# A change to a kernel

A Trainium2 kernel in raw Bass. Each change is traced through the code before it is run; then its result is given, and at the end why.

## The inputs

From the reference program:

~~~python
D_MODEL = 1024
BATCH = 1
SEQ = 1024
DEPTH = 1
DEC_BATCH = 8
DEC_SEQ = 4
PAST_LEN = 8192
PAGE_SIZE = 128
MIX_WIDTH = D_MODEL
CONV_CH = MIX_WIDTH // 2
CONV_K = 3
N_HEADS = 4
V_HEAD = (MIX_WIDTH - CONV_CH) // N_HEADS
QK_HEAD = V_HEAD // 2
ROT_DIM = QK_HEAD // 4
ROPE_THETA = 500000.0
D_FF = -(-8 * D_MODEL // (3 * 256)) * 256
Q_BLOCK = 128
N_MOD = 6
ALPHA = (2.0 * DEPTH) ** 0.25
BETA = (8.0 * DEPTH) ** -0.25
LN_EPS = 1e-5
SPLITS = (CONV_CH, CONV_CH, CONV_CH, N_HEADS * 2 * QK_HEAD, N_HEADS * 2 * QK_HEAD, N_HEADS * V_HEAD)
SPLIT_IDX = tuple(int(i) for i in np.cumsum(SPLITS)[:-1])
IN_WIDTH = sum(SPLITS)
kernel_name = 'hybrid_shortconv_diffattn_step'
~~~

The reference program's inputs, by name, type and shape:

~~~text
x_prompt: float32 [1, 1024, 1024]
x_sample: float32 [8, 4, 1024]
c_prompt: float32 [1, 1024]
c_sample: float32 [8, 1024]
cache_k: float32 [1, 640, 128, 4, 128]
cache_v: float32 [1, 640, 128, 4, 128]
state_conv: float32 [1, 8, 2, 512]
page_table: int32 [8, 64]
w_ada: float32 [1, 1024, 6144]
b_ada: float32 [1, 6144]
w_in: float32 [1, 1024, 3072]
conv_w: float32 [1, 3, 512]
lambda_q1: float32 [1, 64]
lambda_k1: float32 [1, 64]
lambda_q2: float32 [1, 64]
lambda_k2: float32 [1, 64]
subln_g: float32 [1, 128]
w_out: float32 [1, 1024, 1024]
ln1_g: float32 [1, 1024]
ln1_b: float32 [1, 1024]
w_gate: float32 [1, 1024, 2816]
w_up: float32 [1, 1024, 2816]
w_down: float32 [1, 2816, 1024]
ln2_g: float32 [1, 1024]
ln2_b: float32 [1, 1024]
~~~

## The kernel

This version passes the check below. Parts that the changes do not touch are left out, as marked.

~~~python
import math
from contextlib import ExitStack, contextmanager
import numpy as np
import concourse.bass as bass
from concourse import mybir
F32 = mybir.dt.float32
F32R = mybir.dt.float32r
I32 = mybir.dt.int32
ALU = mybir.AluOpType
ACT = mybir.ActivationFunctionType
AX_X = mybir.AxisListType.X
ds = bass.ds
P = 128
QUAD = 32
BANK = 512
ROPE_THETA = 500000.0
LN_EPS = 1e-5
MASKED = -1.0e30
class Shapes:
    def __init__(self, s):
        self.T, self.D = s["x_prompt"][1:]
        self.B, self.S = s["x_sample"][:2]
# ... lines 23 to 73 left out
def build(nc, z, io, const_at, n_const):
    T, D, B, S, H, HD, F = z.T, z.D, z.B, z.S, z.H, z.HD, z.F
    KC, NT, CH, NCH, NF, BS, AW, CC = z.KC, z.NT, z.CH, z.NCH, z.NF, z.BS, z.AW, z.CC
    QK = HD // 2
    SCORE_SCALE = QK ** -0.5
    WB = 256
    FT = WB // P
    GP, RING = 4, 4
    REVS = z.PAGES // (GP * RING)
    NEW0 = z.PAGES * QUAD
    SC = NEW0 + QUAD
    assert z.MODS * D // BANK == 2 * z.MODS
    NG = F // WB
    NB_IN, NB_OUT = z.IN // WB, D // WB
    lam_init = 0.8 - 0.6 * math.exp(-0.3 * 0)
    with ExitStack() as ctx:
        base = [16512]
        def place(name, shape, dt, at):
            return nc.alloc_sbuf_tensor_at(name, shape, dt, offset=at)
        def keep(name, shape, dt=F32):
            n = int(np.prod(shape[1:])) * 4
            at = base[0]
            base[0] += -(-n // 32) * 32
            return place(name, shape, dt, at)
        class Area:
            def __init__(self, at):
                self.at = at
            def __call__(self, name, shape, dt=F32):
                n = int(np.prod(shape[1:])) * 4
                t = place(name, shape, dt, self.at)
                self.at += -(-n // 32) * 32
                return t
        psum = ctx.enter_context(nc.psum_tensor("psum", [P, 8, BANK], F32))
        def sem(name):
            return ctx.enter_context(nc.semaphore(name))
        consts_at = base[0]
        consts = keep("consts", [P, n_const])
        C = lambda name: consts[:, const_at[name][0]:const_at[name][1]]
        ident = C("ident")
# ... lines 113 to 123 left out
        NEG_LAM, COEF = small[:, 6:7], small[:, 8:9]
# ... lines 125 to 202 left out
        h_s = place("h_s", [QUAD, WB], F32, y_s_at + 4 * WB)
        h_t_s_at = ar.at
        h_t_s = ar("h_t_s", [P, NF, QUAD])
# ... lines 206 to 224 left out
        q_store = nc.dram_tensor("q_store", (T, AW), F32, kind="Internal").ap()
        y_conv_store = nc.dram_tensor("y_conv_store", (CC, T), F32, kind="Internal").ap()
        u_ext = nc.dram_tensor("u_ext", (B, S + 2, CC), F32, kind="Internal").ap()
        h_store = nc.dram_tensor("h_store", (F, T), F32, kind="Internal").ap()
# ... lines 229 to 241 left out
        dve_step = sem("dve_step")
        consts_in, c_in, vectors_in, bias_in = sem("consts_in"), sem("c_in"), sem("vectors_in"), sem("bias_in")
        bias_zeroed, silu_zeroed, c_turned, silu_ready = (
            sem("bias_zeroed"), sem("silu_zeroed"), sem("c_turned"), sem("silu_ready"))
# ... lines 246 to 255 left out
        s_done, s_quads_free, s_folded, s_fold_free = (
            sem("s_done"), sem("s_quads_free"), sem("s_folded"), sem("s_fold_free"))
# ... lines 258 to 261 left out
            sem("s_conv_ready"), sem("s_roped"), sem("s_stored"), sem("u_ext_in"))
        q_wide_ready, q_all_done, q_all_kept = sem("q_wide_ready"), sem("q_all_done"), sem("q_all_kept")
        conv_s_in, v_in_rows, qk_in = sem("conv_s_in"), sem("v_in_rows"), sem("qk_in")
        y_conv_kept, y_conv_in, k_rows_turned, k_t_ready = (
            sem("y_conv_kept"), sem("y_conv_in"), sem("k_rows_turned"), sem("k_t_ready"))
        rows_turned, head_ready = sem("rows_turned"), sem("head_ready")
        scores_done, neg_max, score_banks_free = sem("scores_done"), sem("neg_max"), sem("score_banks_free")
        a_ready, a_turned, a_t_ready = sem("a_ready"), sem("a_turned"), sem("a_t_ready")
        pv_done, o_free = sem("pv_done"), sem("o_free")
        k_in = [sem(f"k_in{g}") for g in range(RING)]
        v_in = [sem(f"v_in{g}") for g in range(RING)]
        pages_in = sem("pages_in")
        k_free, v_free, scored, s_bank_free = sem("k_free"), sem("v_free"), sem("scored"), sem("s_bank_free")
        q_ready, new_scored, max_ready, max_turned = (
            sem("q_ready"), sem("new_scored"), sem("max_ready"), sem("max_turned"))
        max_spread, max_back, negmax_ready, exp_done = (
            sem("max_spread"), sem("max_back"), sem("negmax_ready"), sem("exp_done"))
        p_turned, p_by_act, p_by_dve = sem("p_turned"), sem("p_by_act"), sem("p_by_dve")
        o_scaled_ready, o_t_done, o_t_kept = (
            sem("o_scaled_ready"), sem("o_t_done"), sem("o_t_kept"))
        sq_ready, sq_root, o_normed, o_turned, o_hi_done, o_banks_free = (
            sem("sq_ready"), sem("sq_root"), sem("o_normed"), sem("o_turned"), sem("o_hi_done"), sem("o_banks_free"))
        ys_ready, o_aggregated = sem("ys_ready"), sem("o_aggregated")
        os_sq, os_mean, os_root, ys_turned = sem("os_sq"), sem("os_mean"), sem("os_root"), sem("ys_turned")
        y_hi_done, y_lo_done = sem("y_hi_done"), sem("y_lo_done")
        x1_in, ln_in, var_ready, root_ready, norm_ready, x1_ready, x1_scaled, moments_in, x1_odd_ready, xs_normed = (
            sem("x1_in"), sem("ln_in"), sem("var_ready"), sem("root_ready"), sem("norm_ready"), sem("x1_ready"),
            sem("x1_scaled"), sem("moments_in"), sem("x1_odd_ready"), sem("xs_normed"))
        gate_free, up_free, gs_taken, hs_ready, hs_turned, us_taken = (
            sem("gate_free"), sem("up_free"), sem("gs_taken"), sem("hs_ready"), sem("hs_turned"), sem("us_taken"))
        h_stored, x1_times_g = sem("h_stored"), sem("x1_times_g")
        h_in = [sem(f"h_in{j}") for j in range(NF // 2)]
        d_in = [sem(f"d_in{j}") for j in range(4)]
        d_hi_done, d_split, d_used, down_done, down_free = (
            sem("d_hi_done"), sem("d_split"), sem("d_used"), sem("down_done"), sem("down_free"))
        down_quads_in, down_folded, down_s_free = sem("down_quads_in"), sem("down_folded"), sem("down_s_free")
        y_ready, y_pool_ready, y_stored = sem("y_ready"), sem("y_pool_ready"), sem("y_stored")
        TILES = ([i for i in range(NT) if i % 4 in (0, 3)], [i for i in range(NT) if i % 4 in (1, 2)])
        assert 2 * H == B and NT == 2 * REVS and RING == 4 and REVS <= 4
        MISC, ROWS, OUT = 4, 5, 7
        down_bank = lambda par, pair: 0 if pair == DB - 1 else (1, 5)[par] + pair
        POOL_TILES = range(1, NT, 3)
        TPC = CH // P
        UNITS = NCH * KC
        PAIRS = NF // 2
        TB = min(4, NT)
        DB = NT // 2
        MIX0, FF0 = NB_IN, NB_IN + NB_OUT
        PART_ORDER = (0, 1, 3, 4, 2, 5)
        cols_of = "cchhbb"
        in_cols = [2 * CC, 2 * CC + WB, 0, WB, CC, CC + WB] + [3 * CC + WB * j for j in range(6)]
        def stage_end(eng, n):
            eng.drain().then_inc(stage_done, 1)
            eng.wait_ge(stage_done, 4 * n)
        def chain(eng, steps):
            count = [0, 0]
            def link(ins):
                count[1] += 1
                ins.then_inc(steps, 1)
                eng.wait_ge(steps, count[0] + count[1])
            @contextmanager
            def loop(turns, links):
                first = count[0] + count[1]
                with eng.Fori(0, turns) as i:
                    count[0], count[1] = first + i * links, 0
                    yield i
                    assert count[1] == links, (count[1], links)
                count[0], count[1] = first + turns * links, 0
            return link, loop
        def regroup(copy, j):
            got = psum[QUAD * j:QUAD * (j + 1), 0:REVS, :].rearrange("p r n -> p (r n)").rearrange(
                "p (g h a q) -> p g h a q", h=H, a=4, q=8)
            to = p_t[:].rearrange("p (g j) (h q) -> p g j h q", j=4, q=8)
            for a in range(4):
                last = copy(to[QUAD * a:QUAD * (a + 1), :, j], got[:, :, :, a, :])
            return last
        def rope(x1_, x2_, cos, sin, tmp, link, done):
            v = nc.vector
            v.tensor_tensor(tmp[0], x1_, cos, ALU.mult)
            v.tensor_tensor(tmp[1], x2_, sin, ALU.mult)
            v.tensor_tensor(tmp[2], x2_, cos, ALU.mult)
            link(v.tensor_tensor(tmp[3], x1_, sin, ALU.mult))
            v.tensor_tensor(x1_, tmp[0], tmp[1], ALU.subtract)
            v.tensor_tensor(x2_, tmp[2], tmp[3], ALU.add).then_inc(done, 1)
        block = ctx.enter_context(nc.Block())
        def load_pages(eng, par):
            def group(pages, ring, landed, free, b, r, g):
                for j in range(GP):
                    page = eng.value_load(page_row[0:1, ds((b * REVS + r) * (RING * GP) + (g * GP + j), 1)],
                                          min_val=0, max_val=z.POOL - 1)
                    if j == 0:
                        eng.wait_ge(free, (b * REVS + r) * RING + g + 1)
                    eng.dma_start(ring[:, g, j, :], pages[ds(page, 1)].rearrange("o p d -> p (o d)")
                                  ).then_inc(landed[g], 16)
            keys, values = (k_pages, k_ring, k_in, k_free), (v_pages, v_ring, v_in, v_free)
            with eng.Fori(0, REVS) as r:
                for g in range(par, RING, 2):
                    group(*keys, 0, r, g)
# ... lines 360 to 367 left out
        def fetch_head(eng, h):
            for rows, src in ((k_rows, k_out), (q_rows, q_store)):
                eng.dma_start(rows[:], src[:, ds(h * HD, HD)].rearrange("(t p) n -> p t n", p=P)).then_inc(qk_in, 16)
        @block.sync
        def _(sp):
            sp.dma_start(consts[:], io["consts"]).then_inc(consts_in, 16)
            sp.dma_start(c_rows[0:1, :], io["c_prompt"]).then_inc(c_in, 16)
            sp.dma_start(c_rows[1:1 + B, :], io["c_sample"]).then_inc(c_in, 16)
            def load_ada(s, n):
                sp.dma_start(ada_w[:, s], w_ada[:, :, ds(n * BANK, BANK)]).then_inc(ada_in[s], 16)
            load_ada(0, 2 * PART_ORDER[0])
            load_ada(1, 2 * PART_ORDER[0] + 1)
# ... lines 380 to 393 left out
            def load_w(n, w, col):
                if not isinstance(n, int) or n >= 2:
                    sp.wait_ge(s_folded, n - 1)
                s = n % 2
                sp.dma_start(w_raw[:, s], w[:, :, ds(col, WB)]).then_inc(w_in_sem[s], 16)
            for c in range(NCH):
                sp.dma_start(x_rows[:, c * TPC:(c + 1) * TPC, :], x_dram[c * CH:(c + 1) * CH, :].rearrange("(t p) d -> p t d", p=P)
# ... lines 401 to 405 left out
            def store_z(m):
                if m < 4:
                    sp.wait_ge(roped, m + 1)
                else:
                    sp.wait_ge(tm_free, TB + NT * (m + 1))
                to = (q_store, k_out, v_out)[m // 2]
                sp.dma_start(to[:, (m % 2) * WB:(m % 2 + 1) * WB].rearrange("(t p) n -> p t n", p=P),
                             z_rows[:, m % 2]).then_inc(z_stored[m % 2], 16)
            for n in range(2, NB_IN):
# ... lines 415 to 421 left out
                if n - 2 >= 6:
                    store_z(n - 8)
            sp.wait_ge(fm_free, 2 + 6 * FT)
            sp.dma_start(y_conv_store.rearrange("(f p) t -> p f t", p=P), y_conv[:]).then_inc(y_conv_kept, 16)
            store_z(4)
# ... lines 427 to 460 left out
            def load_ff(i, which):
                sp.wait_ge(s_folded, FF0 - 1 + which + 2 * i)
                sp.dma_start(w_raw[:, which], (w_gate, w_up)[which][:, :, ds(i * WB, WB)]).then_inc(w_in_sem[which], 16)
            sp.sem_inc(h_stored, 16)
            load_ff(0, 0)
            load_ff(0, 1)
            def store_h(i):
                sp.wait_ge(up_free, 2 + FT + i * FT)
                sp.dma_start(h_store[ds(i * WB, WB), :].rearrange("(f p) t -> p f t", p=P), h_out[:]).then_inc(h_stored, 16)
            with sp.Fori(0, NG - 1) as i:
                load_ff(i + 1, 0)
# ... lines 472 to 475 left out
            def load_d(nb, pp):
                if pp >= 4:
                    sp.wait_ge(d_used, nb * NF + 4 + 2 * (pp - 3))
                elif not isinstance(nb, int):
                    before = max(p for p in range(PAIRS) if p % 4 == pp)
                    sp.wait_ge(d_used, nb * NF - NF + 4 + 2 * (before + 1))
                sp.dma_start(d_raw[:, pp % 4], w_down[:, 2 * pp:2 * pp + 2, ds(nb * WB, WB)]).then_inc(d_in[pp % 4], 16)
            h_view = h_store.rearrange("(k p) t -> p k t", p=P)
            sp.wait_ge(h_stored, 16 * NG)
            for pp in range(PAIRS):
                if pp == PAIRS - 1:
                    sp.wait_ge(h_stored, 16 * (NG + 1))
                sp.dma_start(h_all[:, 2 * pp:2 * pp + 2, :], h_view[:, 2 * pp:2 * pp + 2, :]).then_inc(h_in[pp], 16)
                load_d(0, pp)
# ... lines 490 to 532 left out
        def _(pe):
            mm, turn = nc.tensor.matmul, nc.tensor.transpose
            pe.wait_ge(consts_in, 16)
            pe.wait_ge(c_in, 32)
            for k in range(KC):
# ... lines 538 to 540 left out
            def ada_fold(i):
# ... lines 542 to 550 left out
                for who, rows in (("pick_prompt", P), ("pick_sample", QUAD)):
                    for j in range(D // BANK):
                        pe.wait_ge(gates_kept, 1 + len(gate_folds))
                        mm(psum[0:rows, 5 + j, :], C(who), ada_out[:, part * D + j * BANK:part * D + (j + 1) * BANK],
                           start=True, stop=True).then_inc(gates_done, 1)
                        gate_folds.append(1)
            gate_folds = []
# ... lines 558 to 570 left out
            def turn_unit(rows, u, c, k):
                pe.wait_ge(x_banks_free, u + 1)
                for t in range(TPC):
                    last = turn(psum[:, u % 4, t * P:(t + 1) * P], rows[:, c * TPC + t, k * P:(k + 1) * P], ident)
                last.then_inc(x_turned, 1)
# ... lines 576 to 579 left out
            def turn_sample():
                for k in range(KC):
                    last = turn(psum[:, 4, k * QUAD:(k + 1) * QUAD], xs_rows[:, k * P:(k + 1) * P], ident[0:QUAD, 0:QUAD])
                last.then_inc(xs_turned, 1)
# ... lines 584 to 587 left out
            def sample_product(n, s):
                pe.wait_ge(w_lo_done, n + 1)
                pe.wait_ge(s_quads_free, n + 1)
                for k in range(KC):
                    q = QUAD * (k % 4)
                    last = mm(psum[q:q + QUAD, 4 + s, 0:WB], x_t_s[:, k, :], w_raw[:, s, k, :],
                              start=k < 4, stop=k >= KC - 4)
                last.then_inc(s_done, 1)
            def sample_fold(n, s, free, value):
                pe.wait_ge(s_quads_free, n + 3)
                pe.wait_ge(free, value)
                mm(psum[0:QUAD, 6 + s, 0:WB], C("quad_fold"), s_quads[:, s, :],
                   start=True, stop=True).then_inc(s_folded, 1)
            PARTS = ((w_hi, x_hi), (w_hi, x_lo), (w_lo, x_hi))
            def by_feature(s, ft):
                for k in range(KC):
                    for j, (w, x) in enumerate(PARTS):
                        for c in range(NCH):
                            last = mm(psum[:, 2 * ft + c, 0:CH], w[:, s, k, ft * P:(ft + 1) * P], x[:, k, c * CH:(c + 1) * CH],
                                      start=k == 0 and j == 0, stop=k == KC - 1 and j == 2)
                return last
            def by_token(s, t):
                for k in range(KC):
                    for j, (w, x) in enumerate(PARTS):
                        last = mm(psum[:, t % TB, 0:WB], x[:, k, t * P:(t + 1) * P], w[:, s, k, :],
                                  start=k == 0 and j == 0, stop=k == KC - 1 and j == 2)
                return last
            with pe.Fori(0, 3) as i:
                for s in range(2):
                    n = 2 * i + s
                    sample_product(n, s)
                    for ft in range(FT):
                        pe.wait_ge(fm_free, FT * n + ft + 1)
                        by_feature(s, ft).then_inc(fm_done, 1)
                    sample_fold(n, s, s_fold_free, n + 1)
            def token_blocks(first, count, tm_before):
                with pe.Fori(0, count // 2) as i:
                    for s in range(2):
                        n = first + 2 * i + s
                        sample_product(n, s)
                        for t in range(NT):
                            pe.wait_ge(tm_free, tm_before + (2 * i + s) * NT + t + 1)
                            by_token(s, t).then_inc(tm_done, 1)
                        sample_fold(n, s, s_fold_free, n + 1)
            pe.wait_ge(fm_free, 2 + 6 * FT)
            token_blocks(6, 6, 0)
            pe.wait_ge(q_wide_ready, 1)
# ... lines 635 to 640 left out
            def turn_head_keys(h):
                pe.wait_ge(qk_in, 32 * h + 32)
                pe.wait_ge(a_t_ready, h * NT + 1)
                for t in range(NT):
                    last = turn(psum[:, ROWS + t // 4, (t % 4) * P:(t % 4 + 1) * P], k_rows[:, t, :], ident)
                last.then_inc(k_rows_turned, 1)
            def turn_head_queries(h):
                pe.wait_ge(k_t_ready, h + 1)
                for t in range(NT):
                    last = turn(psum[:, ROWS + t // 4, (t % 4) * P:(t % 4 + 1) * P], q_rows[:, t, :], ident)
                last.then_inc(rows_turned, 1)
            def scores(n, i, c):
                pe.wait_ge(score_banks_free, 2 * n + c + 1)
                pe.wait_ge(a_t_ready, n + 1)
                for k0 in range(0, (i + 1) * P, BANK):
                    w = min(BANK, (i + 1) * P - k0)
                    last = mm(psum[:, ROWS + k0 // BANK, 0:w], q_zero[:, c, i * P:(i + 1) * P], k_t[:, k0:k0 + w],
                              start=True, stop=True)
                last.then_inc(scores_done, 1)
            def turn_rows(n, i):
                pe.wait_ge(a_ready, n + 2)
                for j in range(i + 1):
                    last = turn(psum[:, ROWS + j // 4, (j % 4) * P:(j % 4 + 1) * P], a_rows[:, j * P:(j + 1) * P], ident)
                last.then_inc(a_turned, 1)
            def weigh_rows(h, n, i):
                pe.wait_ge(a_t_ready, n + 2)
                pe.wait_ge(o_free, n + 1)
                for j in range(i + 1):
                    last = mm(psum[:, OUT, 0:P], a_t[:, j * P:(j + 1) * P],
                              v_rows[:, j, ds(h * HD, HD)], start=j == 0, stop=j == i)
                last.then_inc(pv_done, 1)
            def new_keys(b):
                pe.wait_ge(q_ready, b + 1)
                for h in range(H):
                    for d in range(4):
                        last = mm(psum[QUAD * h:QUAD * (h + 1), MISC, 416:416 + QUAD], q_blocks[:, h, d, :],
                                  k_new_t[:, h * HD + d * QUAD:h * HD + (d + 1) * QUAD], start=d == 0, stop=d == 3)
                last.then_inc(new_scored, 1)
            def key_group(b, r, g):
                n = (b * REVS + r) * RING + g
                pe.wait_ge(k_free, RING + 1 + n)
                pe.wait_ge(s_bank_free, n + 1)
                for h in range(H):
                    for d in range(4):
                        last = mm(psum[QUAD * h:QUAD * (h + 1), g % 2, 0:GP * QUAD], q_blocks[:, h, d, :],
                                  k_turned[:, g % 2, :, h * HD + d * QUAD:h * HD + (d + 1) * QUAD],
                                  start=d == 0, stop=d == 3)
                last.then_inc(scored, 1)
            def value_group(b, r, g, stop):
                pe.wait_ge(v_in[g], (b * REVS + r + 1) * (16 * GP))
                for j in range(GP):
                    for h in range(H):
                        last = mm(psum[QUAD * h:QUAD * (h + 1), 2, 0:P], p_t[:, (r * RING + g) * GP + j, :],
                                  v_ring[:, g, j, h * HD:(h + 1) * HD], start=False, stop=stop and j == GP - 1)
                last.then_inc(v_free, 1)
            def softmax(b, h=None):
                pe.wait_ge(max_ready, b + 1)
                pe.wait_ge(o_t_kept, b + 1)
                turn(psum[0:1, MISC, 0:P], dec[:, 0:1], ident).then_inc(max_turned, 1)
                pe.wait_ge(max_spread, b + 1)
                mm(psum[:, MISC, 256:257], max_row[0:1, 1, :], ident[0:1, 0:1], start=True, stop=True).then_inc(max_back, 1)
                if h is not None:
                    turn_head_keys(h)
# ... lines 704 to 710 left out
                mm(psum[:, MISC, 384:384 + REVS + 1], C("head_fold"), dec[:, 2:3 + REVS], start=True, stop=True)
                turn(psum[0:QUAD, MISC, P:2 * P], s_rows[:, NEW0:SC], ident).then_inc(p_turned, 1)
                pe.wait_ge(p_by_act, b + 1)
                pe.wait_ge(p_by_dve, b + 1)
                for h in range(H):
                    mm(psum[QUAD * h:QUAD * (h + 1), 2, 0:P], p_new[:], v_new[:, h * HD:(h + 1) * HD], start=True, stop=False)
            def by_query(b):
                pe.wait_ge(o_scaled_ready, b + 1)
                mm(psum[:, MISC, 448:448 + H * S], o_scaled[:], C("own_head"), start=True, stop=True).then_inc(o_t_done, 1)
            def step(b, h, half, first=False):
                if first:
                    turn_head_keys(h)
                    turn_head_queries(h)
# ... lines 724 to 729 left out
                for r in range(REVS):
                    n, i = b * REVS + r, TILES[half][r]
                    for g in range(RING):
# ... lines 733 to 736 left out
                        key_group(b, r, g)
                        if not first:
                            value_group(b - 1, r, g, (r, g) == (REVS - 1, RING - 1))
                    weigh_rows(h, n, i)
                if not first:
                    by_query(b - 1)
            step(0, 0, 0, first=True)
            with pe.Fori(0, H - 1) as i:
                step(2 * i + 1, i, 1)
                step(2 * i + 2, i + 1, 0)
            step(B - 1, H - 1, 1)
            softmax(B - 1)
            for r in range(REVS):
                for g in range(RING):
                    value_group(B - 1, r, g, (r, g) == (REVS - 1, RING - 1))
            by_query(B - 1)
            stage_end(pe, 3)
            for t in range(NT):
                pe.wait_ge(o_normed, t + 1)
                if t >= 4:
                    pe.wait_ge(o_banks_free, t - 3)
                for h in range(H):
                    last = turn(psum[:, t % 4, h * P:(h + 1) * P], o_rows[:, t, h * HD:(h + 1) * HD], ident)
                last.then_inc(o_turned, 1)
            pe.wait_ge(os_sq, 1)
            mm(psum[:, 4, 0:B * H * S], C("mean"), o_t_sq[:], start=True, stop=True).then_inc(os_mean, 1)
            for k in range(CC // P):
                last = turn(psum[:, 5, k * QUAD:(k + 1) * QUAD], y_s[:, k * P:(k + 1) * P], ident[0:QUAD, 0:QUAD])
            last.then_inc(ys_turned, 1)
            pe.wait_ge(o_banks_free, NT)
            pe.wait_ge(y_lo_done, 1)
            pe.wait_ge(ys_ready, 1)
            token_blocks(MIX0, NB_OUT, 6 * NT)
            for c in range(NCH):
                pe.wait_ge(x1_ready, (c + 1) * TPC // 2)
                pe.wait_ge(x1_odd_ready, (c + 1) * TPC // 2)
                for k in range(KC):
                    turn_unit(x1, UNITS + c * KC + k, c, k)
            pe.wait_ge(xs_normed, 1)
            turn_sample()
            pe.wait_ge(x_split, 2 + 2 * UNITS)
            pe.wait_ge(xs_ready, 2)
            with pe.Fori(0, NG) as i:
                for s in range(2):
                    n = FF0 + 2 * i + s
                    sample_product(n, s)
                    for ft in range(FT):
                        if s == 0:
                            pe.wait_ge(up_free, i * FT + ft + 1)
                        else:
                            pe.wait_ge(gate_free, i * FT + ft + 1)
                        by_feature(s, ft).then_inc(fm_done, 1)
                    sample_fold(n, s, (gs_taken, us_taken)[s], i + 1)
                pe.wait_ge(consts_in, 16)
                pe.wait_ge(hs_ready, i + 1)
                for ft in range(FT):
                    last = turn(psum[:, 7, WB + ft * QUAD:WB + (ft + 1) * QUAD], h_s[:, ft * P:(ft + 1) * P], ident[0:QUAD, 0:QUAD])
                last.then_inc(hs_turned, 1)
            stage_end(pe, 4)
            with pe.Fori(0, D // WB // 2) as i:
                for par in range(2):
                    nb = 2 * i + par
                    for k in range(NF):
                        pe.wait_ge(d_split, nb * NF + (k + 3))
                        s = (par * NF + k) % 4
                        for t in range(NT):
                            pair = t // 2
                            if k == 0 and t % 2 == 0:
                                pe.wait_ge(down_free, nb * DB + (DB + 1 if pair == DB - 1 else pair + 2))
                            for j, (x, w) in enumerate(((h_hi, d_hi), (h_hi, d_lo), (h_lo, d_hi))):
                                last = mm(psum[:, down_bank(par, pair), (t % 2) * WB:(t % 2 + 1) * WB],
                                          x[:, s, t * P:(t + 1) * P], w[:, s, :],
                                          start=k == 0 and j == 0 and t % 2 == 0, stop=k == NF - 1 and j == 2,
                                          skip_group_check=True)
                        if k == 0:
                            pe.wait_ge(down_quads_in, nb + 1)
                        q = QUAD * (k % 4)
                        last = mm(psum[q:q + QUAD, 4, 0:WB], h_t_s[:, k, :], d_raw[:, (k // 2) % 4, k % 2, :],
                                  start=k < 4, stop=k >= NF - 4)
                        last.then_inc(d_used, 1)
            pe.wait_ge(down_quads_in, 1 + D // WB)
            pe.wait_ge(down_free, 2 * DB + DB * (D // WB - 1))
            for j in range(D // BANK):
                last = mm(psum[0:QUAD, 1 + j, :], C("quad_fold"), down_quads[:, j * BANK:(j + 1) * BANK], start=True, stop=True)
            last.then_inc(down_folded, 1)
        @block.scalar
        def _(act):
            go, copy = nc.scalar.activation, nc.scalar.copy
# ... lines 825 to 838 left out
            def modulate(u, c, k, x, shift, scale):
                act.wait_ge(x_turned, u + 1)
                act.wait_ge(x_split, u + 1)
                go(x[:, u % 2, :], psum[:, u % 4, 0:CH], ACT.Identity, bias=mod_t[:, shift, k, 0:1],
                   scale=mod_t[:, scale, k, 0:1]).then_inc(x_banks_free, 1)
# ... lines 844 to 846 left out
            def w_high(n, s, fills):
                act.wait_ge(w_in_sem[s], 16 * fills)
                if not isinstance(n, int) or n >= 2:
                    act.wait_ge(s_folded, n - 1)
                copy(w_hi[:, s], w_raw[:, s]).then_inc(w_hi_done, 1)
            w_high(0, 0, 1)
            for n in range(NB_IN):
                if n + 1 < NB_IN:
                    w_high(n + 1, (n + 1) % 2, (n + 1) // 2 + 1)
                if n >= 6:
                    m = n - 6
                    if m == 0:
                        act.wait_ge(fm_free, 2 + 6 * FT)
                        act.wait_ge(conv_stored, 16 * (CC // P))
                    if m >= 2:
# ... lines 862 to 876 left out
            def exps(n, i, c):
                act.wait_ge(neg_max, 2 * n + c + 1)
                act.wait_ge(a_ready, n + 1)
                w = (i + 1) * P
                go(e_rows[:, c, 0:w], psum[:, ROWS:ROWS + 2, :].rearrange("p c n -> p (c n)")[:, 0:w], ACT.Exp,
                   bias=soft[:, 2 + c:3 + c], accum_out=soft[:, 4 + c:5 + c]).then_inc(score_banks_free, 1)
            def keep_turned(n, i):
                act.wait_ge(a_turned, n + 2)
                act.wait_ge(pv_done, n + 1)
                w = (i + 1) * P
                copy(a_t[:, 0:w], psum[:, ROWS:ROWS + 2, :].rearrange("p c n -> p (c n)")[:, 0:w]).then_inc(a_t_ready, 1)
            def take_scores(b, r, g):
                n = (b * REVS + r) * RING + g
                act.wait_ge(scored, 3 + n)
                copy(s_rows[:, (r * RING + g) * (GP * QUAD):(r * RING + g + 1) * (GP * QUAD)], psum[:, g % 2, 0:GP * QUAD]
                     ).then_inc(s_bank_free, 1)
            def softmax(b):
                act.wait_ge(negmax_ready, b + 1)
                for r in range(REVS + 1):
                    part = s_rows[:, r * BANK:(r + 1) * BANK] if r < REVS else s_rows[:, NEW0:SC]
                    go(part, part, ACT.Exp, bias=dec[:, 1:2], accum_out=dec[:, 2 + r:3 + r]).then_inc(exp_done, 1)
                act.wait_ge(p_turned, b + 1)
                for j in range(0, 2):
                    last = regroup(copy, j)
                last.then_inc(p_by_act, 1)
            def keep_output(b):
                act.wait_ge(o_t_done, b + 1)
                copy(o_t_all[:, ds(b, 1), :], psum[:, MISC, 448:448 + H * S].rearrange("p (o n) -> p o n", o=1)).then_inc(o_t_kept, 1)
            def step(b, h, half, first=False):
                if not first:
                    softmax(b - 1)
# ... lines 908 to 938 left out
            FILLS = NB_IN // 2
            for j in range(NB_OUT - 1):
                w_high(MIX0 + j + 1, (j + 1) % 2, FILLS + (j + 1) // 2 + 1)
            def roots(count):
                act.wait_ge(var_ready, count)
                var = rstd[:, 0:2 * NT].rearrange("p (t j) -> p t j", j=2)[:, :, 1]
                go(var, var, ACT.Sqrt, bias=eps_col[:])
                var = rstd[0:QUAD, 2 * NT + 1:2 * NT + 2]
                go(var, var, ACT.Sqrt, bias=eps_col[0:QUAD]).then_inc(root_ready, 1)
            def normalise(t, x, done):
                rows = x.shape[0]
                go(x, x, ACT.Identity, bias=rstd[0:rows, 48 + t:49 + t], scale=rstd[0:rows, 32 + t:33 + t]).then_inc(done, 1)
# ... lines 951 to 960 left out
            FILLS = (NB_IN + NB_OUT) // 2
            def gate_up(i, more):
                w_high(FF0 + 1 + 2 * i, 1, FILLS + 1 + i)
                act.wait_ge(x_split, 2 + 2 * UNITS)
                act.wait_ge(h_stored, 16 * i + 16)
                for ft in range(FT):
                    act.wait_ge(fm_done, 6 * FT + 2 * FT * i + ft + 1)
                    go(h_out[:, ft, :], psum[:, 2 * ft:2 * ft + NCH, 0:CH].rearrange("p c n -> p (c n)"), ACT.Silu).then_inc(gate_free, 1)
                act.wait_ge(s_folded, FF0 + 1 + 2 * i)
                act.wait_ge(us_taken, i + 1)
                go(gate_act_s[:], psum[0:QUAD, 6, 0:WB], ACT.Silu).then_inc(gs_taken, 1)
                if more:
                    w_high(FF0 + 2 + 2 * i, 0, FILLS + 2 + i)
# ... lines 974 to 996 left out
        def _(dve):
# ... lines 998 to 1013 left out
            link(v.tensor_scalar(NEG_LAM, small[:, 5:6], -lam_init, None, ALU.add))
            dve.wait_ge(consts_in, 16)
            link(v.tensor_scalar(small[:, 7:8], C("comp1"), NEG_LAM, None, ALU.mult))
            link(v.tensor_tensor(COEF, small[:, 7:8], C("comp0"), ALU.add))
# ... lines 1018 to 1039 left out
            def split(u, c, k, x):
                at = slice(c * CH, (c + 1) * CH)
                dve.wait_ge(x_banks_free, u + 5)
                v.tensor_copy(x_hi[:, k, at], x[:, u % 2, :]).then_inc(x_hi_done, 1)
                dve.wait_ge(x_hi_done, u + 1)
                v.tensor_tensor(x_lo[:, k, at], x[:, u % 2, :], x_hi[:, k, at], ALU.subtract).then_inc(x_split, 1)
            def modulate_sample(shift, scale):
                per_token = lambda m: mod_t[:, m, :, 1:1 + B].unsqueeze(3).to_broadcast([P, KC, B, S])
                out = x_t_s[:].rearrange("p k (b t) -> p k b t", t=S)
                link(v.tensor_tensor(out, psum[:, 4, 0:KC * QUAD].rearrange("p (k b t) -> p k b t", b=B, t=S), per_token(scale), ALU.mult))
                v.tensor_tensor(out, out, per_token(shift), ALU.add).then_inc(xs_ready, 1)
# ... lines 1051 to 1057 left out
            def w_low(n, s):
                dve.wait_ge(w_hi_done, n + 1)
                v.tensor_tensor(w_lo[:, s], w_raw[:, s], w_hi[:, s], ALU.subtract).then_inc(w_lo_done, 1)
            def take_quads(n, s):
                dve.wait_ge(s_done, n + 1)
                v.tensor_copy(s_quads[:, s, :], psum[:, 4 + s, 0:WB]).then_inc(s_quads_free, 1)
            w_low(0, 0)
            for n in range(NB_IN):
# ... lines 1066 to 1069 left out
                for ft in range(FT):
                    if n >= 6:
                        break
                    f = (n % 2) * FT + ft
                    dve.wait_ge(fm_done, FT * n + ft + 1)
                    got = psum[:, 2 * ft:2 * ft + NCH, 0:CH].rearrange("p c n -> p (c n)")
                    u = u_conv[:, f, 2:2 + T]
# ... lines 1077 to 1079 left out
                    elif cols_of[n] == "h":
                        v.tensor_tensor(u, got, u, ALU.mult).then_inc(fm_free, 1)
                        dve.wait_ge(fm_free, 3 + FT * n + ft)
                        link(v.tensor_scalar(y, u_conv[:, f, 0:T], conv_w_t[:, 0, f:f + 1], None, ALU.mult))
                        link(v.scalar_tensor_tensor(y, u_conv[:, f, 1:1 + T], conv_w_t[:, 1, f:f + 1], y, ALU.mult, ALU.add))
# ... lines 1085 to 1130 left out
            def maxima(n, i, c):
                w = (i + 1) * P
                dve.wait_ge(scores_done, 2 * n + c + 1)
                diag = psum[:, ROWS + i // 4, (i % 4) * P:(i % 4 + 1) * P]
                link(v.tensor_tensor(diag, diag, C("causal"), ALU.add))
                link(v.tensor_reduce(soft[:, c:c + 1], psum[:, ROWS:ROWS + 2, :].rearrange("p c n -> p (c n)")[:, 0:w], AX_X, ALU.max))
                v.tensor_scalar(soft[:, 2 + c:3 + c], soft[:, c:c + 1], -1.0, None, ALU.mult).then_inc(neg_max, 1)
            def combine(n, i):
                w = (i + 1) * P
                dve.wait_ge(score_banks_free, 2 * n + 3)
                link(v.reciprocal(soft[:, 6:8], soft[:, 4:6]))
                link(v.tensor_scalar(soft[:, 7:8], soft[:, 7:8], NEG_LAM, None, ALU.mult))
                dve.wait_ge(a_turned, n + 1)
                link(v.tensor_scalar(a_rows[:, 0:w], e_rows[:, 0, 0:w], soft[:, 6:7], None, ALU.mult))
                v.scalar_tensor_tensor(a_rows[:, 0:w], e_rows[:, 1, 0:w], soft[:, 7:8], a_rows[:, 0:w], ALU.mult, ALU.add
                                       ).then_inc(a_ready, 1)
            def take_rows(h, n, i):
                dve.wait_ge(pv_done, n + 2)
                v.bn_stats(o_stats[:, ds((i * H + h) * 6, 6)], psum[:, OUT, 0:P])
                v.tensor_copy(o_rows[:, i, ds(h * HD, HD)], psum[:, OUT, 0:P]).then_inc(o_free, 1)
            q_rows_of = q_all[:].rearrange("p (h d) n -> p h d n", d=4)
            def head_start(h):
                both = psum[:, ROWS:ROWS + -(-T // BANK), 0:CH]
                dve.wait_ge(k_rows_turned, h + 1)
                v.tensor_copy(k_t[:], both.rearrange("p c n -> p (c n)")).then_inc(k_t_ready, 1)
                dve.wait_ge(rows_turned, h + 1)
                for c in range(2):
                    r = slice(c * QK, (c + 1) * QK)
                    last = v.tensor_scalar(q_zero[r, c, :], both[r].rearrange("p c n -> p (c n)"), SCORE_SCALE, None, ALU.mult)
                last.then_inc(head_ready, 1)
            def queries(b):
                dve.wait_ge(scored, 2 + b * (REVS * RING))
                for a in range(4):
                    for c in range(2):
                        r = slice(QUAD * a, QUAD * (a + 1))
                        last = v.tensor_copy(q_blocks[r, :, 2 * c:2 * c + 2, a * 8 + c * S:a * 8 + (c + 1) * S],
                                             q_rows_of[r, :, 2 * c:2 * c + 2, ds(b * S, S)])
                last.then_inc(q_ready, 1)
                dve.wait_ge(new_scored, b + 1)
                v.tensor_tensor(s_rows[:, NEW0:SC].rearrange("p (o n) -> p o n", o=1), psum[:, MISC, 416:416 + QUAD].rearrange("p (o n) -> p o n", o=1),
                                C("new_mask").rearrange("p (b n) -> p b n", n=QUAD)[:, ds(b, 1), :], ALU.add)
            def turn_keys(b, r, g):
                n = (b * REVS + r) * RING + g
                dve.wait_ge(k_in[g], (b * REVS + r + 1) * (16 * GP))
                dve.wait_ge(scored, n + 1)
                v.transpose(k_turned[:, g % 2].rearrange("p j n -> p (j n)"), k_ring[:, g].rearrange("p j n -> p (j n)")
                            ).then_inc(k_free, 1)
            def turn_maxima(b, r):
                dve.wait_ge(s_bank_free, 2 + (b * REVS + r + 1) * RING)
                return v.tensor_reduce(dec[:, 8 + r:9 + r], s_rows[:, r * BANK:(r + 1) * BANK if r < REVS - 1 else SC], AX_X, ALU.max)
# ... lines 1181 to 1201 left out
            def scale_output(b):
                dve.wait_ge(v_free, RING + (b + 1) * (REVS * RING))
                v.tensor_scalar(o_scaled[:], psum[:, 2, 0:P], dec[:, 14:15], None, ALU.mult).then_inc(o_scaled_ready, 1)
            def step(b, h, half, first=False):
                if first:
                    head_start(h)
# ... lines 1208 to 1262 left out
            def residual(x, got, gate, tmp, free, t, j):
                ins = v.tensor_tensor(tmp, got, gate, ALU.mult)
                ins.then_inc(free[0], 1)
                dve.wait_ge(free[0], free[1])
                link(v.scalar_tensor_tensor(x, x, z.ALPHA, tmp, ALU.mult, ALU.add))
                rows = x.shape[0]
                for i in range(x.shape[1] if len(x.shape) == 3 else 1):
                    at = (t + i) * 6 * NB_OUT + 6 * j
                    v.bn_stats(stats[0:rows, ds(at, 6)], x[:, i, :] if len(x.shape) == 3 else x)
            dve.wait_ge(x1_in, 16)
            dve.wait_ge(y_lo_done, 1)
# ... lines 1274 to 1284 left out
                residual(xs_rows[:, cols], psum[0:QUAD, 6 + s, 0:WB], gate_s[:, 0, cols], row_tmp[0:QUAD, 1, :],
                         (s_fold_free, 3 + n), NT, j)
            def moments(count):
                dve.drain().then_inc(moments_in, 1)
                dve.wait_ge(moments_in, count)
                for t in range(NT + 1):
                    rows = P if t < NT else QUAD
                    v.bn_aggr(rstd[0:rows, 2 * t:2 * t + 2], stats[0:rows, 6 * NB_OUT * t:6 * NB_OUT * (t + 1)])
                dve.drain().then_inc(var_ready, 1)
                dve.wait_ge(root_ready, count)
                pairs = rstd[:, 0:2 * NT].rearrange("p (t j) -> p t j", j=2)
                link(v.reciprocal(rstd[:, 32:32 + NT], pairs[:, :, 1]))
                link(v.reciprocal(rstd[0:QUAD, 32 + NT:33 + NT], rstd[0:QUAD, 2 * NT + 1:2 * NT + 2]))
                link(v.scalar_tensor_tensor(rstd[:, 48:48 + NT], pairs[:, :, 0], -1.0, rstd[:, 32:32 + NT], ALU.mult, ALU.mult))
                v.scalar_tensor_tensor(rstd[0:QUAD, 48 + NT:49 + NT], rstd[0:QUAD, 2 * NT:2 * NT + 1], -1.0,
                                       rstd[0:QUAD, 32 + NT:33 + NT], ALU.mult, ALU.mult).then_inc(norm_ready, 1)
            def normalise(t):
                return v.tensor_scalar(x1[:, t, :], x1[:, t, :], rstd[:, 2 * t:2 * t + 1], rstd[:, 32 + t:33 + t], ALU.subtract, ALU.mult)
            moments(1)
            for c in range(NCH):
                for t in range(c * TPC + 1, (c + 1) * TPC, 2):
                    normalise(t).then_inc(x1_odd_ready, 1)
                for k in range(KC):
                    split(UNITS + c * KC + k, c, k, x1_mod)
            dve.wait_ge(xs_turned, 2)
            modulate_sample(2, 3)
            dve.sem_inc(up_free, 2)
            dve.sem_inc(us_taken, 1)
            dve.sem_inc(gs_taken, 1)
            dve.wait_ge(w_lo_done, FF0 + 1)
            def gate_up(i, more):
                w_low(FF0 + 1 + 2 * i, 1)
                take_quads(FF0 + 2 * i, 0)
                if more:
                    w_low(FF0 + 2 + 2 * i, 0)
                take_quads(FF0 + 1 + 2 * i, 1)
                for ft in range(FT):
                    dve.wait_ge(fm_done, 6 * FT + 2 * FT * i + (FT + ft + 1))
                    dve.wait_ge(gate_free, FT * i + ft + 1)
                    h = h_out[:, ft, :]
                    v.tensor_tensor(h, psum[:, 2 * ft:2 * ft + NCH, 0:CH].rearrange("p c n -> p (c n)"), h, ALU.mult).then_inc(up_free, 1)
                dve.wait_ge(s_folded, FF0 + 2 + 2 * i)
                dve.wait_ge(gs_taken, i + 2)
                v.tensor_tensor(h_s[:], psum[0:QUAD, 7, 0:WB], gate_act_s[:], ALU.mult).then_inc(us_taken, 1)
                dve.wait_ge(us_taken, i + 2)
                dve.sem_inc(hs_ready, 1)
                dve.wait_ge(hs_turned, i + 1)
                v.tensor_copy(h_t_s[:, ds(FT * i, FT), :], psum[:, 7, WB:WB + FT * QUAD].rearrange("p (f n) -> p f n", n=QUAD))
            with dve.Fori(0, NG - 1) as i:
                gate_up(i, True)
            gate_up(NG - 1, False)
            stage_end(dve, 4)
            dve.wait_ge(h_stored, 16 * (NG + 1))
            dve.wait_ge(x1_scaled, NT + 1)
            dve.sem_inc(d_used, 4)
            dve.sem_inc(d_split, 2)
            dve.sem_inc(down_free, 2 * DB)
            dve.sem_inc(down_quads_in, 1)
            def take_pair(nb, turn):
                j = (DB - 1 + turn) % DB
                cols = slice(nb * WB, (nb + 1) * WB)
                got = psum[:, down_bank(nb % 2, j), 0:2 * WB].rearrange("p (t n) -> p t n", n=WB)
                gate = gate_p[:, 1, cols].unsqueeze(1).to_broadcast([P, 2, WB])
                residual(x1[:, 2 * j:2 * j + 2, cols], got, gate, down_tmp[:], (down_free, 2 * DB + nb * DB + turn + 1), 2 * j, nb)
            def take_quads_of(nb):
                dve.wait_ge(d_used, 4 + (nb + 1) * NF)
                v.tensor_copy(down_quads[:, nb * WB:(nb + 1) * WB], psum[:, 4, 0:WB]).then_inc(down_quads_in, 1)
            for nb in range(D // WB):
                for k in range(NF):
                    m, s = nb * NF + k, (nb * NF + k) % 4
                    dve.wait_ge(d_hi_done, m + 1)
                    v.tensor_tensor(h_lo[:, s, :], h_all[:, k, :], h_hi[:, s, :], ALU.subtract)
                    v.tensor_tensor(d_lo[:, s, :], d_raw[:, (k // 2) % 4, k % 2, :], d_hi[:, s, :], ALU.subtract).then_inc(d_split, 1)
                    if nb and k == 1:
                        take_quads_of(nb - 1)
                    if nb and k % 2 == 1 and k // 2 < min(DB, PAIRS):
                        take_pair(nb - 1, k // 2)
                for turn in range(PAIRS, DB if nb else 0):
                    take_pair(nb - 1, turn)
            take_quads_of(D // WB - 1)
            for turn in range(DB):
                take_pair(D // WB - 1, turn)
            dve.wait_ge(down_folded, 1)
            for nb in range(D // WB):
# ... lines 1369 to 1384 left out
_NAMES = ["x_prompt", "x_sample", "c_prompt", "c_sample", "cache_k", "cache_v", "state_conv", "page_table",
          "w_ada", "b_ada", "w_in", "conv_w", "lambda_q1", "lambda_k1", "lambda_q2", "lambda_k2", "subln_g",
          "w_out", "ln1_g", "ln1_b", "w_gate", "w_up", "w_down", "ln2_g", "ln2_b"]
def kernel(**inputs):
    import concourse.bacc as bacc
    from concourse.bass_utils import run_bass_kernel_spmd
    nc = bacc.Bacc("TRN2", target_bir_lowering=False, num_devices=1)
    arrays = {n: np.ascontiguousarray(inputs[n]) for n in _NAMES}
    z = Shapes({n: a.shape for n, a in arrays.items()})
    arrays["consts"], const_at = constants(z)
    io = {n: nc.dram_tensor(n, a.shape, mybir.dt.from_np(a.dtype), kind="ExternalInput").ap() for n, a in arrays.items()}
# ... lines 1396 to 1400 left out
    for n, shape in outs:
        io[n] = nc.dram_tensor(n, shape, F32, kind="ExternalOutput").ap()
# ... lines 1403 to 1406 left out
~~~

## The check

Each version is built for the chip and then run in the instruction-level simulator with its race detector on. The run must end, and the outputs must be finite and agree with the reference within bounds. A version can fail by a data race, a semaphore race, a deadlock, NaN or inf, wrong values, a read of memory that it has not written, or a refusal by the build. The simulator fills memory that was never written with NaN and refuses most reads of bytes that still belong to an earlier tile.

## Change 1, to the kernel above

~~~diff
--- before.py
+++ after.py
@@ -289,6 +289,7 @@
             sem("x1_scaled"), sem("moments_in"), sem("x1_odd_ready"), sem("xs_normed"))
         gate_free, up_free, gs_taken, hs_ready, hs_turned, us_taken = (
             sem("gate_free"), sem("up_free"), sem("gs_taken"), sem("hs_ready"), sem("hs_turned"), sem("us_taken"))
+        hs_kept = sem("hs_kept")
         h_stored, x1_times_g = sem("h_stored"), sem("x1_times_g")
         h_in = [sem(f"h_in{j}") for j in range(NF // 2)]
         d_in = [sem(f"d_in{j}") for j in range(4)]
@@ -776,7 +777,13 @@
             turn_sample()
             pe.wait_ge(x_split, 2 + 2 * UNITS)
             pe.wait_ge(xs_ready, 2)
-            with pe.Fori(0, NG) as i:
+            def turn_sample_h(i):
+                pe.wait_ge(consts_in, 16)
+                pe.wait_ge(hs_ready, i + 1)
+                for ft in range(FT):
+                    last = turn(psum[:, 7, WB + ft * QUAD:WB + (ft + 1) * QUAD], h_s[:, ft * P:(ft + 1) * P], ident[0:QUAD, 0:QUAD])
+                last.then_inc(hs_turned, 1)
+            def gate_up(i, first):
                 for s in range(2):
                     n = FF0 + 2 * i + s
                     sample_product(n, s)
@@ -786,12 +793,15 @@
                         else:
                             pe.wait_ge(gate_free, i * FT + ft + 1)
                         by_feature(s, ft).then_inc(fm_done, 1)
+                        if (s, ft) == (0, 0) and not first:
+                            turn_sample_h(i - 1)
+                    if s == 1 and not first:
+                        pe.wait_ge(hs_kept, i)
                     sample_fold(n, s, (gs_taken, us_taken)[s], i + 1)
-                pe.wait_ge(consts_in, 16)
-                pe.wait_ge(hs_ready, i + 1)
-                for ft in range(FT):
-                    last = turn(psum[:, 7, WB + ft * QUAD:WB + (ft + 1) * QUAD], h_s[:, ft * P:(ft + 1) * P], ident[0:QUAD, 0:QUAD])
-                last.then_inc(hs_turned, 1)
+            gate_up(0, True)
+            with pe.Fori(1, NG) as i:
+                gate_up(i, False)
+            turn_sample_h(NG - 1)
             stage_end(pe, 4)
             with pe.Fori(0, D // WB // 2) as i:
                 for par in range(2):
@@ -1312,12 +1322,18 @@
             dve.sem_inc(us_taken, 1)
             dve.sem_inc(gs_taken, 1)
             dve.wait_ge(w_lo_done, FF0 + 1)
-            def gate_up(i, more):
+            def keep_sample_h(i):
+                dve.wait_ge(hs_turned, i + 1)
+                v.tensor_copy(h_t_s[:, ds(FT * i, FT), :], psum[:, 7, WB:WB + FT * QUAD].rearrange("p (f n) -> p f n", n=QUAD)
+                              ).then_inc(hs_kept, 1)
+            def gate_up(i, more, first=False):
                 w_low(FF0 + 1 + 2 * i, 1)
                 take_quads(FF0 + 2 * i, 0)
                 if more:
                     w_low(FF0 + 2 + 2 * i, 0)
                 take_quads(FF0 + 1 + 2 * i, 1)
+                if not first:
+                    keep_sample_h(i - 1)
                 for ft in range(FT):
                     dve.wait_ge(fm_done, 6 * FT + 2 * FT * i + (FT + ft + 1))
                     dve.wait_ge(gate_free, FT * i + ft + 1)
@@ -1328,11 +1344,11 @@
                 v.tensor_tensor(h_s[:], psum[0:QUAD, 7, 0:WB], gate_act_s[:], ALU.mult).then_inc(us_taken, 1)
                 dve.wait_ge(us_taken, i + 2)
                 dve.sem_inc(hs_ready, 1)
-                dve.wait_ge(hs_turned, i + 1)
-                v.tensor_copy(h_t_s[:, ds(FT * i, FT), :], psum[:, 7, WB:WB + FT * QUAD].rearrange("p (f n) -> p f n", n=QUAD))
-            with dve.Fori(0, NG - 1) as i:
+            gate_up(0, True, first=True)
+            with dve.Fori(1, NG - 1) as i:
                 gate_up(i, True)
             gate_up(NG - 1, False)
+            keep_sample_h(NG - 1)
             stage_end(dve, 4)
             dve.wait_ge(h_stored, 16 * (NG + 1))
             dve.wait_ge(x1_scaled, NT + 1)
~~~

### Trace

1. The hunks, in order.
 - Hunk 1 adds one semaphore, `hs_kept`.
 - Hunk 2 (PE) puts the two transposes of `h_s` into `turn_sample_h(i)`: bank 7, columns 256 to 319, waits `consts_in` and `hs_ready`, increments `hs_turned`. The loop body becomes `gate_up(i, first)`.
 - Hunk 3 (PE) calls `turn_sample_h(i - 1)` after `by_feature(0, 0)` of trip i, adds `wait_ge(hs_kept, i)` before the s=1 fold, peels trip 0, runs `Fori(1, NG)`, then `turn_sample_h(NG - 1)`.
 - Hunk 4 (DVE) makes the copy of bank 7 into `h_t_s` a function `keep_sample_h`, which increments `hs_kept`, and calls it for i-1 after the second `take_quads`.
 - Hunk 5 (DVE) drops the copy at the end of a trip, peels trip 0, loops `Fori(1, NG - 1)`, then trip NG-1 and `keep_sample_h(NG - 1)`.

2. Sizes. D_FF = 2816, so NG = 11, NF = 22, FT = 2; NCH = 2 follows from the two banks per `ft`. `by_feature(s, 0)` uses banks 0 and 1, `by_feature(s, 1)` banks 2 and 3. Sample products use banks 4 and 5, folds banks 6 and 7. Only the s=1 fold, the DVE multiply, the transposes and the copy touch bank 7.

3. Coverage of trips. PE runs `gate_up` for 0, then 1 to 10; the transposes run for 0 to 9 inside trips 1 to 10, and 10 after the loop. DVE runs `gate_up` 0, 1 to 9, 10; keeps run for 0 to 8 in trips 1 to 9, 9 in trip 10, 10 after it. Each side makes 11. The slice `ds(FT * (i - 1), FT)` starts at 0 for i=1 and at 18 for i=10; the last keep starts at 20, so `h_t_s` has all 22 blocks written.

4. First trip. On PE, `hs_ready` and `hs_kept` are not waited for. `up_free` begins at 2 by `dve.sem_inc(up_free, 2)`, so waits 1 and 2 pass; `gs_taken` and `us_taken` begin at 1, so both folds pass their wait for 1. DVE then multiplies bank 7 by `gate_act_s` after `s_folded` and `gs_taken` 2, raises `us_taken` to 2, waits for it, and raises `hs_ready` to 1. It needs nothing from PE's trip 1.

5. Can PE and DVE wait on each other in trip i=1? PE waits `up_free` 3, met by DVE's trip-0 product for ft 0, then `hs_ready` 1, met as above. It transposes and raises `hs_turned` to 1. PE goes on with ft 1 (`up_free` 4) and fold 0, which needs `take_quads(FF0+2, 0)` and `gs_taken` 2. That take stands behind only `w_low(FF0+3, 1)` in DVE's trip 1, whose high half waits for `s_folded` FF0+2, the fold that ended trip 0. No cycle so far.

6. Still in trip 1, DVE next runs `w_low(FF0 + 4, 0)`. ACT makes that high half after its Silu of bank 6, which waits for `s_folded` FF0+3 (fold 0 of this trip) and `us_taken` 2. The load of that weight waits for the same fold. All of it lies before the new `hs_kept` wait on PE. Then `take_quads(FF0+3, 1)` needs `s_done` from PE's s=1 product, also before that wait. `keep_sample_h(0)` finds `hs_turned` 1 and raises `hs_kept` to 1. PE's `wait_ge(hs_kept, 1)` is met; the new wait does not close a loop.

7. Middle trip, i=5. PE needs `hs_ready` 5, given at the end of DVE trip 4; the transposes make `hs_turned` 5; DVE trip 5 calls keep(4), waiting for `hs_turned` 5, and gives `hs_kept` 5; PE's fold waits for 5. Last trip, i=10: `more` is False, so the w_low is skipped; keep(9) gives `hs_kept` 10, fold 1 proceeds, DVE gives `hs_ready` 11, PE transposes to `hs_turned` 11, and keep(10) follows. Both then reach `stage_end`.

8. Bank 7: may a transpose meet a DVE read? The multiply of trip i-1 is complete before `hs_ready`, because `dve.wait_ge(us_taken, i + 2)` precedes `sem_inc(hs_ready, 1)`. The older keep(i-2) was awaited by PE through `hs_kept` in trip i-1. The newer keep(i-1) waits for `hs_turned`. The Trainium skill's PSUM page makes any overlap of two engines on a bank and quadrant an error, even with disjoint columns; these waits leave no overlap.

9. And the s=1 fold of trip i against keep(i-1)? Both touch bank 7 quadrant 0. The line `pe.wait_ge(hs_kept, i)` stands before the fold, and the increment rides on the copy itself, so it signals completion. The multiply of trip i-1 is covered by `us_taken` i+1. The fold and the transposes are each whole results with nothing accumulated across them, so clearing has_written bits there loses no partial sum.

10. `h_s`: is it overwritten while PE still reads it? DVE writes it in trip i only after keep(i-1), which waited for `hs_turned` i on the last transpose. The Trainium skill's TensorE page says matmuls complete in program order, so the first transpose is finished as well. Closed by `dve.wait_ge(hs_turned, i + 1)`, called with i-1.

11. Orders that the old tail wait gave. PE formerly ended each trip behind `hs_ready`; now it enters product FF0+2i sooner. That product waits for `w_lo_done` n+1, which carries the weight load and the high half, and for `s_quads_free` n+1. With the initial 2 implied by the n+3 waits, that means bank 4's previous take, index n-2, is done. Banks 0 to 3 keep their `up_free` and `gate_free` waits; bank 6 keeps `gs_taken`.

12. DVE formerly began each trip behind `hs_turned`. Its `w_low(FF0+1+2i, 1)` overwrites `w_lo[:, 1]`, read by PE in trip i-1. DVE itself waited for `s_folded` FF0+2i at the end of trip i-1, and that fold follows those matmuls. `w_low(FF0+2+2i, 0)` follows a high half that waited for fold 0 of trip i, issued after both `by_feature(0, ...)` calls even with the transposes placed between them. `s_quads` slots are rewritten only after a later `s_done`, hence after the previous fold of that slot.

13. Readers of `h_t_s` come in the down products, after `stage_end(pe, 4)`; DVE's last keep precedes its drain in `stage_end(dve, 4)`. Part of SP's tail is left out, but the last transpose and keep stand where they stood relative to the last `up_free`.

14. Operands and build. The transposes and copy have the same shapes and memories as before. `hs_kept` has one incrementing engine and one waiting engine, and rises to i+1 only after `hs_turned` i+1, so no wait has two possible sources. One semaphore is added; some declarations are left out. `Fori` with a start of 1 has no printed precedent, but its first argument is evidently the start; `n - 1` and `b - 1` are already used as expressions.

15. Weighing. No deadlock, unordered access or missing write was found. The riskiest new access is the s=1 fold into bank 7 while the delayed copy may still read it; `pe.wait_ge(hs_kept, i)` closes it. The remaining doubt is builder behaviour on the nonzero loop start. The forecast is that the version passes.

Verdict before the run: it passes the check (chance of passing: 91 in 100).

### Result

The version passed the check.

## Why change 1 passed

A near version failed with a data race:

~~~text
PsumBankConflict: PSUM bank conflict (core 0): PE WRITE(psum) and the earlier DVE READ(psum) both use PSUM bank 7, partitions 0-31, and nothing orders them: the earlier instruction is DVE instruction #1172 and engine PE is only synchronized with DVE instructions through #1171.
Prior Instruction I-11936 : DVE TensorCopy out=[dt.float32@h_t_s_116_set:R[DVE_tmp_11945][[704, 128], [1, 64]]] in=[dt.float32@psum_set+3840:[[4096, 128], [1, 64]]] 
[cut]
~~~

From that version to this one:

~~~diff
--- before.py
+++ after.py
@@ -290,4 +290,5 @@
         gate_free, up_free, gs_taken, hs_ready, hs_turned, us_taken = (
             sem("gate_free"), sem("up_free"), sem("gs_taken"), sem("hs_ready"), sem("hs_turned"), sem("us_taken"))
+        hs_kept = sem("hs_kept")
         h_stored, x1_times_g = sem("h_stored"), sem("x1_times_g")
         h_in = [sem(f"h_in{j}") for j in range(NF // 2)]
@@ -795,4 +796,6 @@
                         if (s, ft) == (0, 0) and not first:
                             turn_sample_h(i - 1)
+                    if s == 1 and not first:
+                        pe.wait_ge(hs_kept, i)
                     sample_fold(n, s, (gs_taken, us_taken)[s], i + 1)
             gate_up(0, True)
@@ -1322,5 +1325,6 @@
             def keep_sample_h(i):
                 dve.wait_ge(hs_turned, i + 1)
-                v.tensor_copy(h_t_s[:, ds(FT * i, FT), :], psum[:, 7, WB:WB + FT * QUAD].rearrange("p (f n) -> p f n", n=QUAD))
+                v.tensor_copy(h_t_s[:, ds(FT * i, FT), :], psum[:, 7, WB:WB + FT * QUAD].rearrange("p (f n) -> p f n", n=QUAD)
+                              ).then_inc(hs_kept, 1)
             def gate_up(i, more, first=False):
                 w_low(FF0 + 1 + 2 * i, 1)
~~~

The delicate place is bank 7, partitions 0-31. The change delays the copy of the transposed `h_s` into DVE's next trip, where PE's s=1 fold writes the same bank.

Before the change the copy ended a DVE trip, ahead of the next trip's `take_quads`. The fold's `pe.wait_ge(s_quads_free, n + 3)` therefore came after it in DVE order. Now `keep_sample_h(i - 1)` follows `take_quads(FF0 + 1 + 2 * i, 1)`, so that wait no longer covers it. `pe.wait_ge(hs_kept, i)` replaces it, met by the increment on the copy itself.

The near version lacks exactly the semaphore, the wait and the increment. Its message names the DVE TensorCopy into `h_t_s` reading `psum_set+3840`, which is 7 × 512 + 256: bank 7, column 256. PE is synchronized only through #1171, one short of the copy #1172; #1171 is likely that second `take_quads`. The printed part does not name the PE write; it is likely the s=1 fold, PE's next write to bank 7.

The deciding rule, in the message and on the Trainium skill's PSUM page, is that two engines on one bank and quadrant must be ordered, even at disjoint columns.

On a chip. No chip run of this version is shown, and a pass in the simulator leaves that open.

The trace in hindsight. The forecast was right. Step 9 decided it: `hs_kept` on the copy orders the s=1 fold. Step 11 listed lost orderings but missed that `s_quads_free` formerly covered the copy. Step 2 is too wide: "Only the s=1 fold, the DVE multiply, the transposes and the copy touch bank 7". Attention uses it through `OUT` = 7, and the down products through `down_bank(1, 2)` = 5 + 2 = 7; the claim holds only within the gate/up loop, and step 13's `stage_end` separates the later use. The other counts hold: 11 calls of `turn_sample_h` and 11 keeps, slices starting at 0, 18 and 20. Step 14 guessed at `Fori` starting at 1, and step 13 rested partly on SP's left-out tail; the run settles both for the checker.

To carry over. When a PSUM read is moved later on its engine, check whether the next writer of that bank was ordered only by a semaphore from an instruction that used to follow the read. If so, look for a completion increment on the read itself and a wait before that write.
